# A change to a kernel

A Trainium2 kernel in Tile. Each change is traced through the code before it is run; then its result is given, and at the end why.

## The reference

~~~python
import jax, jax.numpy as jnp
from jax import lax
import numpy as np
D_MODEL = 2048
BATCH = 1
SEQ = 256
DEPTH = 1
N_HEADS = 16
HEAD_DIM = 128
D_LIN = N_HEADS * HEAD_DIM
CONV_QKV = 4
CHUNK = 64
POOL_WINDOWS = (2, 4, 8, 16)
N_POOL_GROUPS = len(POOL_WINDOWS)
D_POOL = D_MODEL
POOL_GROUP_DIM = D_POOL // N_POOL_GROUPS
D_FF = 5632
CONV_FFN = 3
EPS = 1e-6
D_IN_PROJ = 4 * D_LIN + 2 * N_HEADS + D_POOL + 2 * D_MODEL
kernel_name = "hybrid_gdn_pool_convglu_trunk"
def rmsnorm(x, w):
    xf = x.astype(jnp.float32)
    y = xf * lax.rsqrt(jnp.mean(xf * xf, axis=-1, keepdims=True) + EPS)
    return (y * w.astype(jnp.float32)).astype(x.dtype)
def l2norm(x):
    xf = x.astype(jnp.float32)
    return xf * lax.rsqrt(jnp.sum(xf * xf, axis=-1, keepdims=True) + EPS)
def causal_dwconv(x, w):
    width = w.shape[0]
    seq = x.shape[1]
    xp = jnp.pad(x, ((0, 0), (width - 1, 0), (0, 0)))
    y = xp[:, 0:seq] * w[0]
    for j in range(1, width):
        y = y + xp[:, j:j + seq] * w[j]
    return y
def gated_delta_rule(q, k, v, g, beta):
    f32 = jnp.float32
    q, k, v, g, beta = (t.astype(f32) for t in (q, k, v, g, beta))
    bsz, seq, nh, dk = q.shape
    dv = v.shape[-1]
    pad = (-seq) % CHUNK
    if pad:
        q, k, v = (jnp.pad(t, ((0, 0), (0, pad), (0, 0), (0, 0))) for t in (q, k, v))
        g, beta = (jnp.pad(t, ((0, 0), (0, pad), (0, 0))) for t in (g, beta))
    n_chunks = (seq + pad) // CHUNK
    def to_chunks(t):
        return t.reshape(bsz, n_chunks, CHUNK, nh, t.shape[-1]).transpose(0, 3, 1, 2, 4)
    q, k, v = to_chunks(q), to_chunks(k), to_chunks(v)
    g = g.reshape(bsz, n_chunks, CHUNK, nh).transpose(0, 3, 1, 2)
    beta = beta.reshape(bsz, n_chunks, CHUNK, nh).transpose(0, 3, 1, 2)
    g = jnp.cumsum(g, axis=-1)
    tril = jnp.tril(jnp.ones((CHUNK, CHUNK), dtype=bool))
    strict = jnp.tril(jnp.ones((CHUNK, CHUNK), dtype=bool), k=-1)
    diff = g[..., :, None] - g[..., None, :]
    decay = jnp.exp(jnp.where(tril, diff, -jnp.inf))
    k_beta = k * beta[..., None]
    v_beta = v * beta[..., None]
    lmat = jnp.where(strict, jnp.einsum('bhnid,bhnjd->bhnij', k_beta, k) * decay, 0.0)
    amat = lmat + jnp.eye(CHUNK, dtype=f32)
    rhs = jnp.concatenate([v_beta, k_beta * jnp.exp(g)[..., None]], axis=-1)
    sol = lax.linalg.triangular_solve(amat, rhs, left_side=True, lower=True, unit_diagonal=True)
    u_val = sol[..., :dv]
    w_cum = sol[..., dv:]
    attn_intra = jnp.einsum('bhnid,bhnjd->bhnij', q, k) * decay
    q_decay = q * jnp.exp(g)[..., None]
    k_to_end = k * jnp.exp(g[..., -1:] - g)[..., None]
    chunk_decay = jnp.exp(g[..., -1])
    xs = tuple(jnp.moveaxis(t, 2, 0) for t in (u_val, w_cum, q_decay, attn_intra, k_to_end, chunk_decay))
    def step(state, inp):
        u_c, w_c, qd_c, at_c, ke_c, dec_c = inp
        v_new = u_c - jnp.einsum('bhcd,bhdv->bhcv', w_c, state)
        o_c = jnp.einsum('bhcd,bhdv->bhcv', qd_c, state) + jnp.einsum('bhij,bhjv->bhiv', at_c, v_new)
        state = state * dec_c[..., None, None] + jnp.einsum('bhcd,bhcv->bhdv', ke_c, v_new)
        return state, o_c
    state0 = jnp.zeros((bsz, nh, dk, dv), dtype=f32)
    _, o = lax.scan(step, state0, xs)
    o = o.transpose(1, 0, 3, 2, 4).reshape(bsz, n_chunks * CHUNK, nh, dv)
    return o[:, :seq]
def causal_multiscale_pool(u):
    seq = u.shape[1]
    uf = u.astype(jnp.float32)
    cs = jnp.pad(jnp.cumsum(uf, axis=1), ((0, 0), (1, 0), (0, 0), (0, 0)))
    t = jnp.arange(seq)
    outs = []
    for gi, win in enumerate(POOL_WINDOWS):
        hi = cs[:, 1:, gi]
        lo = cs[:, jnp.maximum(t + 1 - win, 0), gi]
        cnt = jnp.minimum(t + 1, win).astype(jnp.float32)
        outs.append((hi - lo) / cnt[None, :, None])
    pooled = jnp.stack(outs, axis=2)
    return (pooled - uf).astype(u.dtype)
def setup_inputs(seed: int = 0) -> dict:
    key = jax.random.key(seed)
    ks = jax.random.split(key, 20)
    f32 = jnp.float32
    def nrm(k, shape, scale):
        return jax.random.normal(k, shape, f32) * scale
    def gain(k, shape):
        return 1.0 + 0.02 * jax.random.normal(k, shape, f32)
    x = jax.random.normal(ks[0], (BATCH, SEQ, D_MODEL), f32)
    a_init = jax.random.uniform(ks[4], (DEPTH, N_HEADS), f32, 1.0, 16.0)
    dt = jnp.exp(jax.random.uniform(ks[5], (DEPTH, N_HEADS), f32, np.log(1e-3), np.log(1e-1)))
    dt_bias = dt + jnp.log(-jnp.expm1(-dt))
    return {
        "x": x,
        "norm_mix_w": gain(ks[1], (DEPTH, D_MODEL)),
        "w_in": nrm(ks[2], (DEPTH, D_MODEL, D_IN_PROJ), D_MODEL ** -0.5),
        "conv_qkv_w": nrm(ks[3], (DEPTH, CONV_QKV, 3 * D_LIN), CONV_QKV ** -0.5),
        "a_log": jnp.log(a_init),
        "dt_bias": dt_bias,
        "gdn_norm_w": gain(ks[6], (DEPTH, HEAD_DIM)),
        "pool_w": nrm(ks[7], (DEPTH, N_POOL_GROUPS, POOL_GROUP_DIM, POOL_GROUP_DIM), POOL_GROUP_DIM ** -0.5),
        "pool_scale": gain(ks[8], (DEPTH, D_POOL)),
        "w_out": nrm(ks[9], (DEPTH, D_MODEL, D_MODEL), D_MODEL ** -0.5),
        "norm_ffn_w": gain(ks[10], (DEPTH, D_MODEL)),
        "w_up": nrm(ks[11], (DEPTH, D_MODEL, 2 * D_FF), D_MODEL ** -0.5),
        "conv_ffn_w": nrm(ks[12], (DEPTH, CONV_FFN, D_FF), CONV_FFN ** -0.5),
        "conv_ffn_b": nrm(ks[13], (DEPTH, D_FF), 0.02),
        "w_down": nrm(ks[14], (DEPTH, D_FF, D_MODEL), D_FF ** -0.5),
        "norm_final_w": gain(ks[15], (D_MODEL,)),
    }
def reference(x, norm_mix_w, w_in, conv_qkv_w, a_log, dt_bias, gdn_norm_w, pool_w, pool_scale,
              w_out, norm_ffn_w, w_up, conv_ffn_w, conv_ffn_b, w_down, norm_final_w):
    bsz, seq, _ = x.shape
    splits = np.cumsum([D_LIN, D_LIN, D_LIN, D_LIN, N_HEADS, N_HEADS, D_POOL, D_MODEL]).tolist()
    for l in range(DEPTH):
        h = rmsnorm(x, norm_mix_w[l])
        proj = jnp.einsum('bsd,de->bse', h, w_in[l])
        q, k, v, z, b_raw, a_raw, p_in, g_a, g_b = jnp.split(proj, splits, axis=-1)
        qkv = jax.nn.silu(causal_dwconv(jnp.concatenate([q, k, v], axis=-1), conv_qkv_w[l]))
        q, k, v = jnp.split(qkv, 3, axis=-1)
        q = l2norm(q.reshape(bsz, seq, N_HEADS, HEAD_DIM)) * (HEAD_DIM ** -0.5)
        k = l2norm(k.reshape(bsz, seq, N_HEADS, HEAD_DIM))
        v = v.reshape(bsz, seq, N_HEADS, HEAD_DIM)
        beta = jax.nn.sigmoid(b_raw.astype(jnp.float32))
        g_log = -jnp.exp(a_log[l].astype(jnp.float32)) * jax.nn.softplus(
            a_raw.astype(jnp.float32) + dt_bias[l].astype(jnp.float32))
        o = gated_delta_rule(q, k, v, g_log, beta).astype(x.dtype)
        o = rmsnorm(o, gdn_norm_w[l]) * jax.nn.silu(z.reshape(bsz, seq, N_HEADS, HEAD_DIM))
        y_a = o.reshape(bsz, seq, D_LIN)
        pooled = causal_multiscale_pool(p_in.reshape(bsz, seq, N_POOL_GROUPS, POOL_GROUP_DIM))
        y_b = jnp.einsum('bsgc,gcd->bsgd', pooled, pool_w[l]).reshape(bsz, seq, D_POOL) * pool_scale[l]
        mixed = jax.nn.sigmoid(g_a) * y_a + jax.nn.sigmoid(g_b) * y_b
        x = x + jnp.einsum('bsd,de->bse', mixed, w_out[l])
        h = rmsnorm(x, norm_ffn_w[l])
        gate, up = jnp.split(jnp.einsum('bsd,df->bsf', h, w_up[l]), 2, axis=-1)
        gate = causal_dwconv(gate, conv_ffn_w[l]) + conv_ffn_b[l]
        x = x + jnp.einsum('bsf,fd->bsd', jax.nn.gelu(gate, approximate=False) * up, w_down[l])
    return rmsnorm(x, norm_final_w)
_drawn_inputs = setup_inputs
def setup_inputs(seed=0):
    import zlib
    import numpy as np
    out = dict(_drawn_inputs(seed))
    spreads = {}
    factors = {'norm_mix_w': 3.73,
     'gdn_norm_w': 26.761,
     'pool_scale': 22.147,
     'norm_ffn_w': 15.191,
     'conv_ffn_b': 21.378,
     'norm_final_w': 7.545}
    for name, (base, spread) in spreads.items():
        noise = np.random.default_rng([zlib.crc32(name.encode()), seed]).standard_normal(out[name].shape)
        drawn = base * np.exp(spread * noise) if base else spread * noise
        out[name] = __import__('jax').numpy.asarray(drawn.astype(out[name].dtype))
    for name, factor in factors.items():
        out[name] = (out[name] * factor).astype(out[name].dtype)
    return out
~~~

## The kernel

This version passes the check below.

~~~python
from contextlib import ExitStack
import concourse.bass as bass
import concourse.tile as tile
from concourse import bass_utils, mybir
from concourse._compat import with_exitstack
F32 = mybir.dt.float32
F32R = mybir.dt.float32r
I32 = mybir.dt.int32
AF = mybir.ActivationFunctionType
ALU = mybir.AluOpType
P = 128
S = 256
D = 2048
NH = 16
KD = D // P
DFF = 5632
KF = DFF // P
EPS = 1e-6
WINDOWS = (2, 4, 8, 16)
PAD = 16
C_Q, C_K, C_V, C_Z = 0, 2048, 4096, 6144
C_B, C_P, C_GA, C_GB = 8192, 8224, 10272, 12320
B0 = 32
NR = P // B0
AHEAD = 2
WAIT = 5
@with_exitstack
def kernel_body(
    ctx: ExitStack,
    tc: tile.TileContext,
    x: bass.AP,
    norm_mix_w: bass.AP,
    w_in: bass.AP,
    conv_qkv_w: bass.AP,
    a_log: bass.AP,
    dt_bias: bass.AP,
    gdn_norm_w: bass.AP,
    pool_w: bass.AP,
    pool_scale: bass.AP,
    w_out: bass.AP,
    norm_ffn_w: bass.AP,
    w_up: bass.AP,
    conv_ffn_w: bass.AP,
    conv_ffn_b: bass.AP,
    w_down: bass.AP,
    norm_final_w: bass.AP,
    out: bass.AP,
):
    nc = tc.nc
    mm = nc.tensor.matmul
    cpool = ctx.enter_context(tc.tile_pool(name="cpool", bufs=1))
    big = ctx.enter_context(tc.tile_pool(name="big", bufs=1))
    wpool = ctx.enter_context(tc.tile_pool(name="wpool", bufs=3))
    dpool = ctx.enter_context(tc.tile_pool(name="dram", bufs=2, space=bass.MemoryType.DRAM))
    psm = ctx.enter_context(tc.tile_pool(name="psm", bufs=2, space=bass.MemoryType.PSUM))
    psg = ctx.enter_context(tc.tile_pool(name="psg", bufs=4, space=bass.MemoryType.PSUM))
    cnt = [0]
    def nm(s):
        cnt[0] += 1
        return f"{s}_{cnt[0]}"
    def pg(shape=(P, 512)):
        return psg.tile(list(shape), F32, tag="g", name=nm("psg"))
    def cols(w, base, nk):
        return [w[c * 256 : (c + 1) * 256, base : base + 512].rearrange("(k p) f -> p k f", p=P)
                for c in range(nk // 2)]
    srcs = []
    for g in range(4):
        for base in (C_K, C_Q, C_V, C_P, C_GB):
            srcs += cols(w_in[0], base + 512 * g, KD)
            if g == 0 and base == C_K:
                srcs += [w_in[0, c * 1024 : (c + 1) * 1024, C_B : C_B + P].rearrange("(k p) f -> p k f", p=P)
                         for c in range(2)]
        srcs += cols(pool_w[0, g], 0, 4)
        for base in (C_Z, C_GA):
            srcs += cols(w_in[0], base + 512 * g, KD)
    for c in range(4):
        srcs += cols(w_out[0], 512 * c, KD)
    for c in range(DFF // 512):
        srcs += cols(w_up[0], 512 * c, KD) + cols(w_up[0], DFF + 512 * c, KD)
    for c in range(4):
        srcs += cols(w_down[0], 512 * c, KF)
    made = []
    taken = [0]
    def weights():
        begin(taken[0] + AHEAD + 1)
        taken[0] += 1
        return made[taken[0] - 1]
    def begin(n):
        while len(made) < min(len(srcs), n):
            src = srcs[len(made)]
            shape = list(src.shape)
            raw = wpool.tile(shape, F32, tag="raw", name=nm("raw"), bufs=4)
            nc.sync.dma_start(raw, src)
            hi = wpool.tile(shape, F32R, tag="whi", name=nm("whi"))
            nc.scalar.copy(hi, raw)
            lo = wpool.tile(shape, F32R, tag="wlo", name=nm("wlo"))
            nc.vector.tensor_tensor(lo, raw, hi.bitcast(F32), op=ALU.subtract)
            made.append((hi, lo))
    side_work = [iter(())]
    def side():
        next(side_work[0], None)
    def drain():
        for _ in side_work[0]:
            pass
    def gemm_b(rh, rl, nk):
        ps = psm.tile([P, 4, S], F32, tag="m", name=nm("psm"))
        for c in range(nk // 2):
            hi, lo = weights()
            for kk in range(2):
                k = 2 * c + kk
                for f in range(4):
                    w = hi[:, kk, f * P : (f + 1) * P]
                    mm(ps[:, f, :], w, rh(k), start=(k == 0 and f % 2 == 0), stop=False,
                       skip_group_check=True)
                    mm(ps[:, f, :], w, rl(k), start=False, stop=False, skip_group_check=True)
                for f in range(4):
                    mm(ps[:, f, :], lo[:, kk, f * P : (f + 1) * P], rh(k), start=False,
                       stop=(k == nk - 1), skip_group_check=True)
                side()
        return ps
    def gemm_a(lh, ll, nk):
        ps = psm.tile([P, 2, 512], F32, tag="m", name=nm("psm"))
        for c in range(nk // 2):
            hi, lo = weights()
            for kk in range(2):
                k = 2 * c + kk
                for t in range(2):
                    mm(ps[:, t, :], lh(k, t), hi[:, kk, :], start=(k == 0), stop=False)
                    mm(ps[:, t, :], ll(k, t), hi[:, kk, :], start=False, stop=False)
                    mm(ps[:, t, :], lh(k, t), lo[:, kk, :], start=False, stop=(k == nk - 1))
                side()
        return ps
    ones = cpool.tile([P, P], F32, name="ones")
    nc.gpsimd.memset(ones, 1.0)
    ident = cpool.tile([P, P], F32, name="ident")
    nc.gpsimd.affine_select(ident, ones, pattern=[[-1, P]], compare_op=ALU.is_equal, fill=0.0, base=0,
                            channel_multiplier=1)
    epsx = cpool.tile([P, 2], F32, name="epsx")
    nc.gpsimd.memset(epsx, -0.5)
    def mtile(i, shape, dt, name):
        return big.tile(shape, dt, tag=f"m{i}", name=name)
    mix = tc.tile_pool(name="mix", bufs=1)
    mp = mix.__enter__()
    nmrows = mp.tile([KD, P], F32, tag="w1", name="nmrows")
    nc.scalar.dma_start(nmrows, norm_mix_w[0].rearrange("(r p) -> r p", p=P))
    x0 = []
    for c in range(4):
        xc = mtile(c, [P, 2, 512], F32, f"x0_{c}")
        nc.sync.dma_start(xc, x[0, :, c * 512 : (c + 1) * 512].rearrange("(t p) d -> p t d", p=P))
        x0.append(xc)
        begin(c + 1)
    nmw = cpool.tile([P, KD], F32, name="nmw")
    pv = pg()
    nc.tensor.transpose(pv[:, :KD], nmrows, ident[:KD, :KD])
    nc.vector.tensor_copy(nmw, pv[:, :KD])
    xhi = big.tile([P, KD, S], F32R, tag="xhi", name="xhi")
    xlo = big.tile([P, KD, S], F32R, tag="xlo", name="xlo")
    for k2 in range(KD // 2):
        pt = pg([P, 2, S])
        for kk in range(2):
            k = 2 * k2 + kk
            for t in range(2):
                nc.tensor.transpose(pt[:, kk, t * P : (t + 1) * P], x0[k // 4][:, t, (k % 4) * P : (k % 4 + 1) * P],
                                    ident)
        for kk in range(2):
            k = 2 * k2 + kk
            nc.scalar.activation(xhi[:, k, :], pt[:, kk, :], AF.Copy, scale=nmw[:, k : k + 1])
            nc.vector.scalar_tensor_tensor(xlo[:, k, :], pt[:, kk, :], nmw[:, k : k + 1], xhi[:, k, :].bitcast(F32),
                                           op0=ALU.mult, op1=ALU.subtract)
    def xh(k):
        return xhi[:, k, :]
    def xl(k):
        return xlo[:, k, :]
    ps_k0 = gemm_b(xh, xl, KD)
    NV = 16 + 16 + 1 + KF
    V_PS, V_FFN, V_GDN, V_CB = 0, 16, 32, 33
    vrows = mp.tile([NV, P], F32, tag="th", name="vrows")
    for off, n, src in ((V_PS, 16, pool_scale), (V_FFN, 16, norm_ffn_w), (V_GDN, 1, gdn_norm_w), (V_CB, KF, conv_ffn_b)):
        nc.scalar.dma_start(vrows[off : off + n, :], src[0].rearrange("(r p) -> r p", p=P))
    cqrows = mp.tile([96, 2, P], F32, tag="cy", bufs=2, name="cqrows")
    nc.scalar.dma_start(cqrows, conv_qkv_w.rearrange("o j (r p) -> (o j r) p", p=P)
                        .rearrange("(a q) p -> q a p", a=2))
    cfrows = mp.tile([66, 2, P], F32, tag="cy", bufs=2, name="cfrows")
    nc.scalar.dma_start(cfrows, conv_ffn_w.rearrange("o j (r p) -> (o j r) p", p=P)
                        .rearrange("(a q) p -> q a p", a=2))
    alb = cpool.tile([P, NH], F32, name="alb")
    nc.scalar.dma_start(alb, a_log[0].partition_broadcast(P))
    dtb = cpool.tile([P, NH], F32, name="dtb")
    nc.scalar.dma_start(dtb, dt_bias[0].partition_broadcast(P))
    vec = cpool.tile([P, NV], F32, name="vec")
    pv = pg()
    nc.tensor.transpose(pv[:, :NV], vrows, ident[:NV, :NV])
    nc.vector.tensor_copy(vec, pv[:, :NV])
    cqw = cpool.tile([P, 192], F32, name="cqw")
    pv = pg()
    for a in range(2):
        nc.tensor.transpose(pv[:, a * 96 : (a + 1) * 96], cqrows[:, a, :], ident[:96, :96])
    nc.vector.tensor_scalar(cqw, pv[:, :192], 0.5, None, op0=ALU.mult)
    cfw = cpool.tile([P, 132], F32, name="cfw")
    pv = pg()
    for a in range(2):
        nc.tensor.transpose(pv[:, a * 66 : (a + 1) * 66], cfrows[:, a, :], ident[:66, :66])
    nc.vector.tensor_copy(cfw, pv[:, :132])
    psh = cpool.tile([P, 16], F32, name="psh")
    nc.vector.tensor_scalar(psh, vec[:, V_PS : V_PS + 16], 0.5, None, op0=ALU.mult)
    gw4 = cpool.tile([P, 1], F32, name="gw4")
    nc.vector.tensor_scalar(gw4, vec[:, V_GDN : V_GDN + 1], 0.25, None, op0=ALU.mult)
    def rstd_rows(ssq, dst):
        ms = cpool.tile([P, 2], F32, name=nm("ms"))
        nc.vector.tensor_scalar(ms, ssq, 1.0 / D, EPS, op0=ALU.mult, op1=ALU.add)
        rs = cpool.tile([P, 2], F32, name=nm("rs"))
        nc.gpsimd.tensor_tensor(rs, ms, epsx, op=ALU.pow)
        if dst is None:
            return rs
        pr = pg()
        for t in range(2):
            dg = cpool.tile([P, P], F32, tag="diag", bufs=2, name=nm("diag"))
            nc.vector.tensor_scalar(dg, ident, rs[:, t : t + 1], None, op0=ALU.mult)
            mm(pr[:, t * P : (t + 1) * P], ones, dg, start=True, stop=True)
        nc.vector.tensor_copy(dst, pr[:, :S])
        return rs
    ssq4 = cpool.tile([P, 2, 4], F32, tag="ssq4", name="ssq4a")
    for c in range(4):
        for t in range(2):
            junk = cpool.tile([P, 512], F32, tag="sqj", name=nm("junk"))
            nc.scalar.activation(junk, x0[c][:, t, :], AF.Square, accum_out=ssq4[:, t, c : c + 1])
    ssq = cpool.tile([P, 2], F32, name="ssq")
    nc.vector.tensor_reduce(ssq, ssq4, axis=mybir.AxisListType.X, op=ALU.add)
    rb1 = cpool.tile([P, S], F32, tag="rb", name="rb1")
    rstd_rows(ssq, rb1)
    rb4 = rb1.unsqueeze(1).to_broadcast([P, 4, S])
    tri1 = mp.tile([P, 2, P], F32, name="tri1")
    nc.gpsimd.affine_select(tri1[:, 0, :], ones, pattern=[[1, P]], compare_op=ALU.is_ge, fill=0.0, base=0,
                            channel_multiplier=-1)
    nc.gpsimd.tensor_copy(tri1[:, 1, :], ones)
    low = mp.tile([P, P], F32, name="low")
    nc.gpsimd.affine_select(low, ones, pattern=[[-1, P]], compare_op=ALU.is_gt, fill=0.0, base=0,
                            channel_multiplier=1)
    onesr = mp.tile([P, P], F32R, name="onesr")
    nc.vector.tensor_copy(onesr, ones)
    lowr = mp.tile([P, P], F32R, name="lowr")
    nc.vector.tensor_copy(lowr, low)
    def same_block(b, name, tag):
        e = mp.tile([P, P // b, b], F32, tag=tag, name=name)
        o3 = ones.rearrange("p (n b) -> p n b", b=b)
        nc.gpsimd.affine_select(e, o3, pattern=[[-b, P // b], [0, b]], compare_op=ALU.is_ge, fill=0.0,
                                base=0, channel_multiplier=1)
        nc.gpsimd.affine_select(e, e, pattern=[[b, P // b], [0, b]], compare_op=ALU.is_ge, fill=0.0,
                                base=b - 1, channel_multiplier=-1)
        return e
    eb = same_block(B0, "eb", "eb")
    idb = mp.tile([P, 8, B0], F32, name="idb")
    for cq in range(4):
        pr = slice(32 * cq, 32 * cq + 32)
        nc.gpsimd.affine_select(idb[pr], ones[pr, 0:1].unsqueeze(2).to_broadcast([32, 8, B0]),
                                pattern=[[-1, 8], [1, B0]], compare_op=ALU.is_equal, fill=0.0, base=-8 * cq,
                                channel_multiplier=0)
    tio = mp.tile([P, PAD], F32, name="tio")
    nc.gpsimd.iota(tio, pattern=[[1, PAD]], base=1, channel_multiplier=0, allow_small_or_imprecise_dtypes=True)
    icnt = mp.tile([P, 4, PAD], F32, name="icnt")
    for g, w in enumerate(WINDOWS):
        nc.vector.tensor_scalar(icnt[:, g, :], tio, float(w), None, op0=ALU.min)
    nc.vector.reciprocal(icnt, icnt)
    pba = pg([P, S])
    for c in range(2):
        hi, lo = weights()
        for kk in range(8):
            k = 8 * c + kk
            mm(pba, hi[:, kk, :], xhi[:, k, :], start=(k == 0), stop=False)
            mm(pba, hi[:, kk, :], xlo[:, k, :], start=False, stop=False)
            mm(pba, lo[:, kk, :], xhi[:, k, :], start=False, stop=(k == KD - 1))
    bat = mp.tile([32, S], F32, tag="u", name="bat")
    nc.vector.tensor_tensor(bat, pba[:32, :], rb1[:32, :], op=ALU.mult)
    pbt = pg([P, 2, 32])
    for t in range(2):
        nc.tensor.transpose(pbt[:, t, :], bat[:, t * P : (t + 1) * P], ident[:32, :32])
    beta = mp.tile([P, 2, NH], F32, name="beta")
    nc.scalar.activation(beta, pbt[:, :, 0:NH], AF.Tanh, scale=0.5)
    nc.vector.tensor_scalar(beta, beta, 0.5, 0.5, op0=ALU.mult, op1=ALU.add)
    av = mp.tile([P, 2, NH], F32, name="av")
    nc.vector.tensor_tensor(av, pbt[:, :, NH : 2 * NH], dtb.unsqueeze(1).to_broadcast([P, 2, NH]), op=ALU.add)
    na = mp.tile([P, 2, NH], F32, name="na")
    nc.vector.tensor_scalar(na, av, -1.0, None, op0=ALU.mult)
    nc.vector.tensor_tensor(na, na, av, op=ALU.min)
    uu = mp.tile([P, 2, NH], F32, name="uu")
    nc.scalar.activation(uu, na, AF.Exp)
    s1 = mp.tile([P, 2, NH], F32, name="s1")
    nc.vector.tensor_scalar(s1, uu, 2.0, None, op0=ALU.add)
    nc.vector.reciprocal(s1, s1)
    nc.vector.tensor_tensor(s1, s1, uu, op=ALU.mult)
    s2 = mp.tile([P, 2, NH], F32, name="s2")
    nc.vector.tensor_tensor(s2, s1, s1, op=ALU.mult)
    lp = mp.tile([P, 2, NH], F32, name="lp")
    nc.vector.tensor_scalar(lp, s2, 2.0 / 19.0, 2.0 / 17.0, op0=ALU.mult, op1=ALU.add)
    for n in (15, 13, 11, 9, 7, 5, 3, 1):
        nc.vector.tensor_tensor(lp, lp, s2, op=ALU.mult)
        nc.vector.tensor_scalar(lp, lp, 2.0 / n, None, op0=ALU.add)
    nc.vector.tensor_tensor(lp, lp, s1, op=ALU.mult)
    nc.vector.tensor_scalar(av, av, 0.0, None, op0=ALU.max)
    nc.vector.tensor_tensor(lp, lp, av, op=ALU.add)
    ea = mp.tile([P, NH], F32, name="ea")
    nc.scalar.activation(ea, alb, AF.Exp)
    nc.vector.tensor_scalar(ea, ea, -1.0, None, op0=ALU.mult)
    glog = mp.tile([P, 2, NH], F32, name="glog")
    nc.vector.tensor_tensor(glog, lp, ea.unsqueeze(1).to_broadcast([P, 2, NH]), op=ALU.mult)
    ghi = mp.tile([P, 2, NH], F32R, name="ghi")
    nc.vector.tensor_copy(ghi, glog)
    glo = mp.tile([P, 2, NH], F32, name="glo")
    nc.vector.tensor_tensor(glo, glog, ghi.bitcast(F32), op=ALU.subtract)
    half = mp.tile([P, 2, 1], F32, name="half")
    nc.gpsimd.memset(half, 0.5)
    mhi = []
    mlo = []
    def conv_silu(ps, kind, g, dst):
        gs = mp.tile([P, 4, S], F32, tag="th", name=nm("cgs"))
        nc.vector.tensor_tensor(gs, ps, rb4, op=ALU.mult)
        y = mp.tile([P, 4, S], F32, tag="cy", bufs=2, name=nm("cy"))
        for f in range(4):
            r = kind * 16 + 4 * g + f
            def w(j):
                return cqw[:, j * 48 + r : j * 48 + r + 1]
            nc.scalar.activation(y[:, f, :], gs[:, f, :], AF.Copy, scale=w(3))
            for j in (2, 1, 0):
                s = 3 - j
                nc.vector.scalar_tensor_tensor(y[:, f, s:], gs[:, f, : S - s], w(j), y[:, f, s:],
                                               op0=ALU.mult, op1=ALU.add)
        th = mp.tile([P, 4, S], F32, tag="th", name=nm("th"))
        nc.scalar.activation(th, y, AF.Tanh)
        nc.vector.scalar_tensor_tensor(dst, th, 1.0, y, op0=ALU.add, op1=ALU.mult)
    def gdn(g, kq, vT, res):
        ga0 = mp.tile([P, 4, 512], F32, tag="ga0", name=nm("ga0"))
        ga1 = mp.tile([P, 4, 256], F32, tag="ga1", name=nm("ga1"))
        vt = mp.tile([P, 2, 4, P], F32, tag="vt", name=nm("vt"))
        ssk = mp.tile([P, 2, 4], F32, tag="ssk", name=nm("ssk"))
        nk = mp.tile([P, 2, 4], F32, tag="nk", name=nm("nk"))
        sj = mp.tile([P, 2, 4], F32, tag="sj", name=nm("sj"))
        dec0 = mp.tile([P, 4, S], F32, tag="dec0", name=nm("dec0"))
        dec1 = mp.tile([P, 4, P], F32, tag="dec1", name=nm("dec1"))
        for hp in range(2):
            h0 = 2 * hp
            rx = []
            for part, gp in (("h", ghi.bitcast(F32)), ("l", glo)):
                r0 = mp.tile([P, 2, 2, P], F32R, tag="r0" + part, name=nm("r0"))
                r1 = mp.tile([P, 2, P], F32R, tag="r1" + part, name=nm("r1"))
                for i in range(2):
                    hh = 4 * g + h0 + i
                    nc.vector.tensor_scalar(r0[:, i], tri1, gp[:, 0, hh : hh + 1], None, op0=ALU.mult)
                    nc.vector.tensor_scalar(r1[:, i], tri1[:, 0, :], gp[:, 1, hh : hh + 1], None, op0=ALU.mult)
                rx.append((r0, r1))
            yield
            pd0 = pg([P, 2, S])
            pd1 = pg([P, 2, P])
            for n, (r0, r1) in enumerate(rx):
                mm(pd0, lowr, r0, start=(n == 0), stop=False, skip_group_check=True)
                mm(pd1, lowr, r1, start=(n == 0), stop=(n == 1), skip_group_check=True)
            for n, (r0, r1) in enumerate(rx):
                mm(pd0[:, :, P:S], onesr, r1, start=False, stop=(n == 1), skip_group_check=True)
            nc.scalar.activation(dec0[:, h0 : h0 + 2, :], pd0, AF.Exp)
            nc.scalar.activation(dec1[:, h0 : h0 + 2, :], pd1, AF.Exp)
            for d in (dec0[:, h0 : h0 + 2, 0:P], dec1[:, h0 : h0 + 2, :]):
                nc.gpsimd.affine_select(d, d, pattern=[[0, 2], [1, P]], compare_op=ALU.is_ge, fill=0.0, base=0,
                                        channel_multiplier=-1)
            yield
        for hp in range(2):
            h0 = 2 * hp
            hs = slice(h0, h0 + 2)
            grams = []
            for h in (h0, h0 + 1):
                pg0 = pg()
                mm(pg0, kq[:, h, 0, 0:P], kq[:, h, :, :], start=True, stop=True)
                pg1 = pg([P, 2, P])
                mm(pg1, kq[:, h, 0, P:S], kq[:, h, :, P:S], start=True, stop=True)
                jk = mp.tile([P, P], F32, tag="jk", name=nm("jk"))
                for t, src in ((0, pg0[:, 0:P]), (1, pg1[:, 0, :])):
                    nc.vector.tensor_tensor_reduce(jk, src, ident, scale=1.0, scalar=0.0, op0=ALU.mult,
                                                   op1=ALU.add, accum_out=ssk[:, t, h : h + 1])
                grams.append((pg0, pg1))
                yield
            nc.vector.tensor_scalar(ssk[:, :, hs], ssk[:, :, hs], EPS, None, op0=ALU.add)
            nc.gpsimd.tensor_tensor(nk[:, :, hs], ssk[:, :, hs], half.to_broadcast([P, 2, 2]), op=ALU.pow)
            nc.vector.reciprocal(sj[:, :, hs], ssk[:, :, hs])
            nc.vector.tensor_tensor(sj[:, :, hs], sj[:, :, hs], beta[:, :, 4 * g + h0 : 4 * g + h0 + 2], op=ALU.mult)
            for h in (h0, h0 + 1):
                pg0, pg1 = grams[h - h0]
                nc.vector.scalar_tensor_tensor(ga0[:, h, :].rearrange("p (a s) -> p a s", a=2),
                                               pg0.rearrange("p (a s) -> p a s", a=2), sj[:, 0, h : h + 1],
                                               dec0[:, h, :].unsqueeze(1).to_broadcast([P, 2, S]),
                                               op0=ALU.mult, op1=ALU.mult)
                nc.vector.scalar_tensor_tensor(ga1[:, h, :].rearrange("p (a s) -> p a s", a=2),
                                               pg1, sj[:, 1, h : h + 1],
                                               dec1[:, h, :].unsqueeze(1).to_broadcast([P, 2, P]),
                                               op0=ALU.mult, op1=ALU.mult)
                yield
        def lt(h, t):
            return ga0[:, h, 0:P] if t == 0 else ga1[:, h, 0:P]
        cd = mp.tile([P, 2, 2, 2, B0], F32, tag="cd", name=nm("cd"))
        for r in range(NR):
            rs = slice(B0 * r, B0 * (r + 1))
            for t, gt in ((0, ga0), (1, ga1)):
                nc.gpsimd.tensor_copy(cd[rs, :, t], gt[rs, :, rs].rearrange("p (a i) c -> p a i c", a=2))
        cdd = dpool.tile([8, P, B0], F32, tag="cdd", name=nm("cdd"))
        nc.sync.dma_start(cdd.rearrange("q p i -> p q i"), cd.rearrange("p a t i c -> p (a t i) c"))
        lb = mp.tile([P, B0, B0], F32, tag="T", name=nm("lb"))
        for cq in range(4):
            nc.sync.dma_start(lb[32 * cq : 32 * cq + 32], cdd.rearrange("q (r j) i -> (q r) j i", j=B0))
        yield
        for h in (0, 1):
            pvt = pg([P, 2, P])
            for t in range(2):
                nc.tensor.transpose(pvt[:, t, :], vT[:, h, t * P : (t + 1) * P], ident)
            for t in range(2):
                nc.scalar.activation(vt[:, t, h, :], pvt[:, t, :], AF.Copy, scale=nk[:, t, h : h + 1])
            yield
        for h in (2, 3):
            yield
            pvt = pg([P, 2, P])
            for t in range(2):
                nc.tensor.transpose(pvt[:, t, :], vT[:, h, t * P : (t + 1) * P], ident)
            for t in range(2):
                nc.scalar.activation(vt[:, t, h, :], pvt[:, t, :], AF.Copy, scale=nk[:, t, h : h + 1])
        for _ in range(WAIT):
            yield
        tb = mp.tile([P, 8, B0], F32, tag="tb", name=nm("tb"))
        tmp = mp.tile([P, 8, B0], F32, tag="tmp", name=nm("tmp"))
        nc.vector.tensor_copy(tb, idb)
        for j in range(B0 - 1):
            tv = tmp[:, :, j + 1 :]
            nc.vector.tensor_tensor(tv, lb[:, j, j + 1 :].unsqueeze(1).to_broadcast([P, 8, B0 - 1 - j]),
                                    tb[:, :, j : j + 1].to_broadcast([P, 8, B0 - 1 - j]), op=ALU.mult)
            nc.vector.tensor_tensor(tb[:, :, j + 1 :], tb[:, :, j + 1 :], tv, op=ALU.subtract)
            if j % 3 == 2:
                yield
        tbd = dpool.tile([32, 4, 8 * B0], F32, tag="tbd", name=nm("tbd"))
        for cq in range(4):
            nc.sync.dma_start(tbd[:, cq], tb[32 * cq : 32 * cq + 32].rearrange("p c i -> p (c i)"))
        tct = mp.tile([P, 8, B0], F32, tag="r1l", name=nm("tct"))
        nc.sync.dma_start(tct, tbd.rearrange("(q r) a (c i) -> q (r a c) i", q=8, i=B0).rearrange("q p i -> p q i"))
        for _ in range(WAIT + 1):
            yield
        tcm = mp.tile([P, 8, B0], F32, tag="r1h", name=nm("tcm"))
        nc.vector.transpose(tcm.rearrange("p q c -> p (q c)"), tct.rearrange("p q c -> p (q c)"))
        Ta = mp.tile([P, 8, P], F32, tag="T", name=nm("T"))
        TTa = mp.tile([P, 8, P], F32, tag="TT", name=nm("TT"))
        for hf in range(2):
            for tc_, dst in ((tcm, Ta), (tct, TTa)):
                qs = slice(4 * hf, 4 * hf + 4)
                nc.gpsimd.tensor_tensor(dst[:, qs].rearrange("p q (r c) -> p q r c", c=B0),
                                        tc_[:, qs].unsqueeze(2).to_broadcast([P, 4, NR, B0]),
                                        eb.unsqueeze(1).to_broadcast([P, 4, NR, B0]), op=ALU.mult)
            yield
        probs = [(t, i) for t in range(2) for i in range(2)]
        T = [Ta[:, 4 * hp : 4 * hp + 4].rearrange("p (t i) c -> p t i c", t=2) for hp in range(2)]
        TT = [TTa[:, 4 * hp : 4 * hp + 4].rearrange("p (t i) c -> p t i c", t=2) for hp in range(2)]
        U = []
        for hp in range(2):
            pu = pg([P, 2, 2, P])
            for t, i in probs:
                mm(pu[:, t, i, :], lt(2 * hp + i, t), T[hp][:, t, i, :], start=True, stop=True)
            u = mp.tile([P, 2, 2, P], F32, tag="U", bufs=2, name=nm("U"))
            nc.scalar.copy(u, pu)
            U.append(u)
            yield
        for hp in range(2):
            px = pg([P, 2, 2, P])
            for t, i in probs:
                mm(px[:, t, i, :], TT[hp][:, t, i, :], U[hp][:, t, i, :], start=True, stop=True)
            for o in (0, 64):
                nc.vector.tensor_scalar(T[hp][o + 32 : o + 64, :, :, o : o + 32],
                                        px[o + 32 : o + 64, :, :, o : o + 32], -1.0, None, op0=ALU.mult)
            yield
        for hp in range(2):
            pt = pg([P, 2, 2, P])
            for t, i in probs:
                nc.tensor.transpose(pt[:, t, i, :], T[hp][:, t, i, :], ident)
            nc.scalar.copy(TT[hp], pt)
            yield
        lo, up = slice(0, 64), slice(64, 128)
        U = []
        for hp in range(2):
            pu = pg([P, 2, 2, 64])
            for t, i in probs:
                mm(pu[up, t, i, :], lt(2 * hp + i, t)[lo, up], T[hp][lo, t, i, lo], start=True, stop=True)
            u = mp.tile([P, 2, 2, 64], F32, tag="U", bufs=2, name=nm("U"))
            nc.scalar.copy(u[up], pu[up])
            U.append(u)
        yield
        for hp in range(2):
            px = pg([P, 2, 2, 64])
            for t, i in probs:
                mm(px[lo, t, i, :], U[hp][up, t, i, :], TT[hp][up, t, i, up], start=True, stop=True)
            nc.vector.tensor_scalar(TT[hp][lo, :, :, up], px[lo], -1.0, None, op0=ALU.mult)
        yield
        w1 = mp.tile([P, 4, P], F32, tag="w1", name=nm("w1"))
        w2 = mp.tile([P, 4, P], F32, tag="w2", name=nm("w2"))
        pw = pg([P, 4, P])
        for h in range(4):
            mm(pw[:, h, :], TT[h // 2][:, 0, h % 2, :], vt[:, 0, h, :], start=True, stop=True)
        nc.scalar.copy(w1, pw)
        yield
        pr = pg([P, 4, P])
        for h in range(4):
            mm(pr[:, h, :], ga0[:, h, P : 2 * P], w1[:, h, :], start=True, stop=True)
        nc.vector.tensor_tensor(vt[:, 1], vt[:, 1], pr, op=ALU.subtract)
        yield
        pw = pg([P, 4, P])
        for h in range(4):
            mm(pw[:, h, :], TT[h // 2][:, 1, h % 2, :], vt[:, 1, h, :], start=True, stop=True)
        nc.scalar.copy(w2, pw)
        yield
        on = mp.tile([P, 4, S], F32, tag="dec0", name=nm("on"))
        ro = mp.tile([P, 2, 4], F32, tag="ro", name=nm("ro"))
        pos = []
        o2 = []
        for hp in range(2):
            hs = slice(2 * hp, 2 * hp + 2)
            po = pg([P, 2, S])
            for i in range(2):
                h = 2 * hp + i
                mm(po[:, i, :], w1[:, h, :], ga0[:, h, 256:512], start=(i == 0), stop=False,
                   skip_group_check=True)
                mm(po[:, i, P:S], w2[:, h, :], ga1[:, h, P : 2 * P], start=False, stop=True,
                   skip_group_check=True)
            q2 = kq[:, hs, 1, :]
            nc.gpsimd.tensor_tensor(q2, q2, q2, op=ALU.mult)
            nc.gpsimd.tensor_scalar(q2, q2, EPS * P, None, op0=ALU.mult)
            o2 = kq[:, hs, 0, :]
            nc.scalar.activation(o2, po, AF.Square, scale=float(P) ** -0.5)
            nc.gpsimd.tensor_tensor(o2, o2, q2, op=ALU.add)
            nc.scalar.copy(on[:, hs, :], po)
            yield
        yield
        pn = pg([P, 2, 4])
        for t in range(2):
            for h in range(4):
                mm(pn[:, t, h : h + 1], kq[:, h, 0, t * P : (t + 1) * P], ones[:, 0:1], start=True, stop=True)
        nc.vector.tensor_scalar(ro, pn, EPS * EPS * P, None, op0=ALU.add)
        nc.gpsimd.tensor_tensor(ro, ro, epsx[:, 0:1].unsqueeze(2).to_broadcast([P, 2, 4]), op=ALU.pow)
        row = dpool.tile([P, 8], F32, tag="row", name=nm("row"))
        nc.sync.dma_start(row, ro.rearrange("p t h -> p (t h)"))
        rob = mp.tile([P, 8 * P], F32, tag="T", name=nm("rob"))
        nc.sync.dma_start(rob, row.rearrange("k q -> (k q)").partition_broadcast(P))
        for _ in range(WAIT + 2):
            yield
        for hp in range(2):
            oh = on[:, 2 * hp : 2 * hp + 2, :].rearrange("p i (t k) -> p i t k", t=2)
            rv = rob.rearrange("p (k t h) -> p h t k", t=2, h=4)[:, 2 * hp : 2 * hp + 2]
            nc.gpsimd.tensor_tensor(oh, oh, rv, op=ALU.mult)
        res.append(on)
    for g in range(4):
        kq = mp.tile([P, 4, 2, S], F32, tag="kq", bufs=1, name=nm("kq"))
        vT = mp.tile([P, 4, S], F32, tag="vT", bufs=1, name=nm("vT"))
        for kind, dst in ((1, kq[:, :, 0, :]), (0, kq[:, :, 1, :]), (2, vT)):
            ps = ps_k0 if kind == 1 and g == 0 else gemm_b(xh, xl, KD)
            conv_silu(ps, kind, g, dst)
        res = []
        side_work[0] = gdn(g, kq, vT, res)
        win = WINDOWS[g]
        ps = gemm_b(xh, xl, KD)
        phi = mp.tile([P, 4, S], F32R, tag="phi", name=nm("phi"))
        plo = mp.tile([P, 4, S], F32R, tag="plo", name=nm("plo"))
        for hf in range(2):
            fs = slice(2 * hf, 2 * hf + 2)
            u = mp.tile([P, 2, PAD + S], F32, tag="u", name=nm("u"))
            nc.gpsimd.memset(u[:, :, 0:PAD], 0.0)
            nc.vector.tensor_tensor(u[:, :, PAD:], ps[:, fs, :], rb4[:, fs, :], op=ALU.mult)
            src = u
            sh = 1
            k = 0
            while sh < win:
                nx = mp.tile([P, 2, PAD + S], F32, tag=f"ws{k % 2}", name=nm("ws"))
                if 2 * sh < win:
                    nc.gpsimd.memset(nx[:, :, 0:sh], 0.0)
                nc.gpsimd.tensor_tensor(nx[:, :, sh:], src[:, :, sh:], src[:, :, : PAD + S - sh], op=ALU.add)
                src = nx
                sh *= 2
                k += 1
            pl = mp.tile([P, 2, PAD + S], F32, tag=f"ws{k % 2}", name=nm("pl"))[:, :, PAD:]
            nc.gpsimd.tensor_scalar(pl, src[:, :, PAD:], 1.0 / win, None, op0=ALU.mult)
            nc.gpsimd.tensor_tensor(pl[:, :, 0:PAD], src[:, :, PAD : 2 * PAD],
                                    icnt[:, g, :].unsqueeze(1).to_broadcast([P, 2, PAD]), op=ALU.mult)
            nc.gpsimd.tensor_tensor(pl, pl, u[:, :, PAD:], op=ALU.subtract)
            nc.scalar.copy(phi[:, fs, :], pl)
            nc.vector.tensor_tensor(plo[:, fs, :], pl, phi[:, fs, :].bitcast(F32), op=ALU.subtract)
        ps = gemm_b(xh, xl, KD)
        tb = mp.tile([P, 4, S], F32, tag="th", name=nm("tb"))
        nc.vector.tensor_tensor(tb, ps, rb4, op=ALU.mult)
        nc.scalar.activation(tb, tb, AF.Tanh, scale=0.5)
        ps = gemm_b(lambda k: phi[:, k, :], lambda k: plo[:, k, :], 4)
        yb = mp.tile([P, 4, S], F32, tag="cy", bufs=2, name=nm("yb"))
        for f in range(4):
            nc.scalar.activation(yb[:, f, :], ps[:, f, :], AF.Copy, scale=psh[:, 4 * g + f : 4 * g + f + 1])
        nc.vector.scalar_tensor_tensor(yb, tb, 1.0, yb, op0=ALU.add, op1=ALU.mult)
        ps = gemm_b(xh, xl, KD)
        tz = mp.tile([P, 4, S], F32, tag="th", name=nm("tz"))
        sz = mp.tile([P, 4, S], F32, tag="cy", bufs=2, name=nm("sz"))
        nc.vector.tensor_tensor(sz, ps, rb4, op=ALU.mult)
        nc.scalar.activation(tz, sz, AF.Tanh, scale=0.5)
        nc.vector.scalar_tensor_tensor(sz, tz, 1.0, sz, op0=ALU.add, op1=ALU.mult)
        ps = gemm_b(xh, xl, KD)
        ta = mp.tile([P, 4, S], F32, tag="th", name=nm("ta"))
        nc.vector.tensor_tensor(ta, ps, rb4, op=ALU.mult)
        nc.scalar.activation(ta, ta, AF.Tanh, scale=0.5)
        nc.vector.scalar_tensor_tensor(sz, ta, 1.0, sz, op0=ALU.add, op1=ALU.mult)
        drain()
        nc.vector.scalar_tensor_tensor(sz, res[0], gw4, sz, op0=ALU.mult, op1=ALU.mult)
        nc.vector.tensor_tensor(sz, sz, yb, op=ALU.add)
        mh = mtile(g, [P, 4, S], F32R, f"mhi{g}")
        ml = mtile(4 + g, [P, 4, S], F32R, f"mlo{g}")
        nc.scalar.copy(mh, sz)
        nc.vector.tensor_tensor(ml, sz, mh.bitcast(F32), op=ALU.subtract)
        mhi.append(mh)
        mlo.append(ml)
    mix.__exit__(None, None, None)
    def at(tiles):
        return lambda k, t: tiles[k // 4][:, k % 4, t * P : (t + 1) * P]
    fp = ctx.enter_context(tc.tile_pool(name="ffn", bufs=1))
    xt = fp.tile([P, 2, D], F32, name="xt")
    nc.scalar.dma_start(xt, x[0].rearrange("(t p) d -> p t d", p=P))
    fhi = big.tile([P, KD, S], F32R, tag="xhi", name="fhi")
    flo = big.tile([P, KD, S], F32R, tag="xlo", name="flo")
    ssq4 = cpool.tile([P, 2, 4], F32, tag="ssq4", name="ssq4b")
    for c in range(4):
        ps = gemm_a(at(mhi), at(mlo), KD)
        xs = xt[:, :, c * 512 : (c + 1) * 512]
        nc.vector.tensor_tensor(xs, xs, ps, op=ALU.add)
        for t in range(2):
            jk = cpool.tile([P, 512], F32, tag="sqj", name=nm("sqj"))
            nc.scalar.activation(jk, xs[:, t, :], AF.Square, accum_out=ssq4[:, t, c : c + 1])
        for k2 in range(2):
            pt = pg([P, 2, S])
            for kk in range(2):
                k = 4 * c + 2 * k2 + kk
                for t in range(2):
                    nc.tensor.transpose(pt[:, kk, t * P : (t + 1) * P], xt[:, t, k * P : (k + 1) * P], ident)
            for kk in range(2):
                k = 4 * c + 2 * k2 + kk
                nw = vec[:, V_FFN + k : V_FFN + k + 1]
                nc.scalar.activation(fhi[:, k, :], pt[:, kk, :], AF.Copy, scale=nw)
                nc.vector.scalar_tensor_tensor(flo[:, k, :], pt[:, kk, :], nw, fhi[:, k, :].bitcast(F32),
                                               op0=ALU.mult, op1=ALU.subtract)
    ssq2 = cpool.tile([P, 2], F32, name="ssq2")
    nc.vector.tensor_reduce(ssq2, ssq4, axis=mybir.AxisListType.X, op=ALU.add)
    rb2 = cpool.tile([P, S], F32, tag="rb", name="rb2")
    rstd_rows(ssq2, rb2)
    hhi = []
    hlo = []
    rb2b = rb2.unsqueeze(1).to_broadcast([P, 4, S])
    for c in range(DFF // 512):
        ps = gemm_b(lambda k: fhi[:, k, :], lambda k: flo[:, k, :], KD)
        gs = fp.tile([P, 4, S], F32, tag="gs", bufs=2, name=nm("gs"))
        nc.vector.tensor_tensor(gs, ps, rb2b, op=ALU.mult)
        y = fp.tile([P, 4, S], F32, tag="y", name=nm("y"))
        for f in range(4):
            r = 4 * c + f
            nc.vector.tensor_scalar(y[:, f, :], gs[:, f, :], cfw[:, 2 * KF + r : 2 * KF + r + 1],
                                    vec[:, V_CB + r : V_CB + r + 1], op0=ALU.mult, op1=ALU.add)
            for j in (1, 0):
                s = 2 - j
                nc.vector.scalar_tensor_tensor(y[:, f, s:], gs[:, f, : S - s], cfw[:, j * KF + r : j * KF + r + 1],
                                               y[:, f, s:], op0=ALU.mult, op1=ALU.add)
        nc.scalar.activation(y, y, AF.Gelu)
        nc.gpsimd.tensor_tensor(y, y, rb2b, op=ALU.mult)
        ps = gemm_b(lambda k: fhi[:, k, :], lambda k: flo[:, k, :], KD)
        nc.vector.tensor_tensor(gs, ps, y, op=ALU.mult)
        if c < 4:
            hh = mtile(c, [P, 4, S], F32R, f"hhi{c}")
            hl = mtile(4 + c, [P, 4, S], F32R, f"hlo{c}")
        else:
            hh = fp.tile([P, 4, S], F32R, name=f"hhi{c}")
            hl = fp.tile([P, 4, S], F32R, name=f"hlo{c}")
        nc.scalar.copy(hh, gs)
        nc.vector.tensor_tensor(hl, gs, hh.bitcast(F32), op=ALU.subtract)
        hhi.append(hh)
        hlo.append(hl)
    nfin = big.tile([P, D], F32, tag="xhi", name="nfin")
    nc.scalar.dma_start(nfin, norm_final_w.partition_broadcast(P))
    ssq5 = cpool.tile([P, 2, 4], F32, name="ssq5")
    for c in range(4):
        ps = gemm_a(at(hhi), at(hlo), KF)
        xs = xt[:, :, c * 512 : (c + 1) * 512]
        nc.vector.tensor_tensor(xs, xs, ps, op=ALU.add)
        for t in range(2):
            jk = cpool.tile([P, 512], F32, tag="sqj", name=nm("sqj"))
            nc.scalar.activation(jk, xs[:, t, :], AF.Square, accum_out=ssq5[:, t, c : c + 1])
    ssq6 = cpool.tile([P, 2], F32, name="ssq6")
    nc.vector.tensor_reduce(ssq6, ssq5, axis=mybir.AxisListType.X, op=ALU.add)
    rs = rstd_rows(ssq6, None)
    for c in range(4):
        for t in range(2):
            xs = xt[:, t, c * 512 : (c + 1) * 512]
            nc.vector.scalar_tensor_tensor(xs, xs, rs[:, t : t + 1], nfin[:, c * 512 : (c + 1) * 512],
                                           op0=ALU.mult, op1=ALU.mult)
            nc.sync.dma_start(out[0, t * P : (t + 1) * P, c * 512 : (c + 1) * 512], xs)
_INS = ["x", "norm_mix_w", "w_in", "conv_qkv_w", "a_log", "dt_bias", "gdn_norm_w", "pool_w", "pool_scale",
        "w_out", "norm_ffn_w", "w_up", "conv_ffn_w", "conv_ffn_b", "w_down", "norm_final_w"]
_OUTS = [((1, 256, 2048), "float32")]
def kernel(**inputs):
    import numpy as _np
    import concourse.bacc as _bacc
    import concourse.tile as _tile
    from concourse import mybir as _mybir
    from concourse.bass_utils import run_bass_kernel_spmd as _run
    nc = _bacc.Bacc("TRN2", target_bir_lowering=False, num_devices=1)
    arrays, args = {}, []
    for name in _INS:
        a = _np.ascontiguousarray(inputs[name])
        if a.dtype.kind in "iu":
            a = a.astype(_np.int64)
        arrays[f"in_{name}_dram"] = a
        args.append(nc.dram_tensor(f"in_{name}_dram", a.shape, _mybir.dt.from_np(a.dtype), kind="ExternalInput").ap())
    for i, (shape, dtype) in enumerate(_OUTS):
        dt = _mybir.dt.from_np(_np.dtype(dtype))
        args.append(nc.dram_tensor(f"out_{i}_dram", shape, dt, kind="ExternalOutput").ap())
    with _tile.TileContext(nc, schedule_with_timeline_sim=True) as tc:
        kernel_body(tc, *args)
    r = _run(nc, [arrays], core_ids=[0])
    got = tuple(r.results[0][f"out_{i}_dram"] for i in range(len(_OUTS)))
    return got[0]
~~~

## The check

Each version is built for the chip and then run in the instruction-level simulator with its race detector on. The run must end, and the outputs must be finite and agree with the reference within bounds. A version can fail by a data race, a semaphore race, a deadlock, NaN or inf, wrong values, a read of memory that it has not written, or a refusal by the build. The simulator fills memory that was never written with NaN and refuses most reads of bytes that still belong to an earlier tile. Tile gives a tile its slot at its first write; tiles of one tag take their slots in the order in which the code first writes them, while other ready work may be reordered; a deadlock over slots is found when the kernel is built.

## Change 1, to the kernel above

~~~diff
--- before.py
+++ after.py
@@ -404,20 +404,6 @@
         for cq in range(4):
             nc.sync.dma_start(lb[32 * cq : 32 * cq + 32], cdd.rearrange("q (r j) i -> (q r) j i", j=B0))
         yield
-        for h in (0, 1):
-            pvt = pg([P, 2, P])
-            for t in range(2):
-                nc.tensor.transpose(pvt[:, t, :], vT[:, h, t * P : (t + 1) * P], ident)
-            for t in range(2):
-                nc.scalar.activation(vt[:, t, h, :], pvt[:, t, :], AF.Copy, scale=nk[:, t, h : h + 1])
-            yield
-        for h in (2, 3):
-            yield
-            pvt = pg([P, 2, P])
-            for t in range(2):
-                nc.tensor.transpose(pvt[:, t, :], vT[:, h, t * P : (t + 1) * P], ident)
-            for t in range(2):
-                nc.scalar.activation(vt[:, t, h, :], pvt[:, t, :], AF.Copy, scale=nk[:, t, h : h + 1])
         for _ in range(WAIT):
             yield
         tb = mp.tile([P, 8, B0], F32, tag="tb", name=nm("tb"))
@@ -435,7 +421,14 @@
             nc.sync.dma_start(tbd[:, cq], tb[32 * cq : 32 * cq + 32].rearrange("p c i -> p (c i)"))
         tct = mp.tile([P, 8, B0], F32, tag="r1l", name=nm("tct"))
         nc.sync.dma_start(tct, tbd.rearrange("(q r) a (c i) -> q (r a c) i", q=8, i=B0).rearrange("q p i -> p q i"))
-        for _ in range(WAIT + 1):
+        for h in range(4):
+            yield
+            pvt = pg([P, 2, P])
+            for t in range(2):
+                nc.tensor.transpose(pvt[:, t, :], vT[:, h, t * P : (t + 1) * P], ident)
+            for t in range(2):
+                nc.scalar.activation(vt[:, t, h, :], pvt[:, t, :], AF.Copy, scale=nk[:, t, h : h + 1])
+        for _ in range(WAIT - 3):
             yield
         tcm = mp.tile([P, 8, B0], F32, tag="r1h", name=nm("tcm"))
         nc.vector.transpose(tcm.rearrange("p q c -> p (q c)"), tct.rearrange("p q c -> p (q c)"))
@@ -550,10 +543,11 @@
         kq = mp.tile([P, 4, 2, S], F32, tag="kq", bufs=1, name=nm("kq"))
         vT = mp.tile([P, 4, S], F32, tag="vT", bufs=1, name=nm("vT"))
         for kind, dst in ((1, kq[:, :, 0, :]), (0, kq[:, :, 1, :]), (2, vT)):
+            if kind == 2:
+                res = []
+                side_work[0] = gdn(g, kq, vT, res)
             ps = ps_k0 if kind == 1 and g == 0 else gemm_b(xh, xl, KD)
             conv_silu(ps, kind, g, dst)
-        res = []
-        side_work[0] = gdn(g, kq, vT, res)
         win = WINDOWS[g]
         ps = gemm_b(xh, xl, KD)
         phi = mp.tile([P, 4, S], F32R, tag="phi", name=nm("phi"))
~~~

### Trace

1. Hunks in order.
- Hunk 1 removes the `vT` transposes and `vt` writes after the `lb` DMAs, with 4 yields. It touches `vT`, `vt`, `nk` and psg tag "g".
- Hunk 2 reinserts them after the `tct` DMA, one yield before each head, and shortens the wait from `WAIT + 1` = 6 to `WAIT - 3` = 2 yields.
- Hunk 3 creates the `gdn` generator before the v GEMM instead of after its `conv_silu`. This shifts where every `gdn` step is traced against the writes of `vT`, `kq`, and the tags "th", "cy" and "m".

2. Dependencies follow trace order, so each `gdn` segment must be placed against the main code. `gemm_b` calls `side()` once per k, which gives 16 calls for `KD`. Call n runs the code between yield n-1 and yield n. Yields in the new version:
- Decay loop: 2 per hp, Y1 to Y4.
- Gram loop: 2 + 2 per hp, Y5 to Y8 and Y9 to Y12.
- `cd` copies, `cdd` and `lb` DMAs: Y13.
- `range(WAIT)`: Y14 to Y18.
- Solve loop, j in 0..30, yielding at `j % 3 == 2`, so j = 2, 5, ..., 29: 10 yields, Y19 to Y28.
- j = 30, the `tbd` and `tct` DMAs, then the `yield` for h = 0: Y29.
- Transposes of h = 0, 1, 2 end at Y30, Y31, Y32. The transpose of h = 3 ends at Y33, and Y34 is the second wait.

3. Is `vT` read before it is written? The v GEMM supplies calls 1 to 16, which end at Y16, inside the first wait. `conv_silu(ps, kind, g, dst)` with `dst = vT` then traces `scalar_tensor_tensor(dst, th, 1.0, y, ...)` over all of `[P, 4, S]`. The first read, `transpose(pvt[:, t, :], vT[:, h, t * P : (t + 1) * P], ident)`, comes in call 30, inside the pool-input GEMM (calls 17 to 32). Head 3 is read in call 33, the first k of the g_b GEMM. All four reads follow the write by at least 13 calls. The old position would have put the first read at call 14, before the write, and hunk 1 removes it. No other line of `gdn` names `vT`.

4. Are the other inputs of calls 1 to 16 written in time? The grams read `kq[:, h, 0, 0:P]` and `kq[:, h, :, :]`. The loop order is kind 1, 0, 2, so both `conv_silu` calls that write `kq[:, :, 0, :]` and `kq[:, :, 1, :]` are traced before the generator's first step. `ghi`, `glo`, `beta`, `tri1`, `lowr`, `onesr` and `half` are written before the g loop.

5. Is `vt` complete before use, and `nk` before that? `nk[:, :, hs]` is written by the gpsimd `pow` in calls 7 and 11, and the `activation(... scale=nk[:, t, h : h + 1])` reads come in calls 30 to 33. Tag "nk" has one tile per g. The first reader of `vt` is `mm(pw[:, h, :], TT[...], vt[:, 0, h, :], ...)`. After Y34 come Y35 and Y36 (`Ta`/`TTa`), Y37 to Y42 (three hp loops), Y43 and Y44, so `pw` falls in call 45. All (t, h) slices of `vt` exist by call 33.

6. Is a stale generator or `res` possible? For g ≥ 1 the k and q GEMMs call `side()` on the previous generator, which `drain()` exhausted, so `next(..., None)` does nothing. `res` is rebound at `kind == 2` on every g and is visible after the loop. The remaining yields are Y45 to Y47, Y48 and Y49 (`po`), Y50, and Y51 to Y57. Calls available: 16 + 16 + 16 + 4 + 16 + 16 = 84. The tail and `res.append(on)` run in call 58, inside the z GEMM (calls 53 to 68), before `res[0]` is read.

7. Do slots deadlock in mp? `gdn` uses tags ga0, ga1, vt, ssk, nk, sj, dec0, dec1, r0h/r0l/r1h/r1l, jk, cd, T, tb, tmp, TT, U, w1, w2, ro. The main loop uses th, cy, kq, vT, phi, plo, u, ws0/ws1. The main `tb` has `tag="th"`, so it is separate from tag "tb". The two sets do not overlap.
- Tag T: `lb` is written in call 13 and last read in call 29. `Ta` is first written in call 35 and last read through the T views before `rob` is written in call 51. `rob` is last read in call 58.
- Tags r1l, r1h: the `r1` tiles are last read in call 4, `tct` is written in call 29 and `tcm` in call 35.
- Tag dec0: last read in call 12, and `on` is first written in call 48. `on` of g-1 is read by `scalar_tensor_tensor(sz, res[0], gw4, sz, ...)`, traced before the next g begins, so `dec0` in call 2 follows its release.
- Tag w1: `nmrows` was read in the prologue.
- `vT` of g is last read in call 33 and `kq` in call 51, ahead of the next g's writes.

Every first write follows, in trace order, the last read of the slot's earlier holder.

8. PSUM. Tag "g" has 4 slots of one bank. The gram loop holds four tiles at once (`pg0`, `pg1` for two heads), written in calls 5 and 6 and last read in calls 7 and 8. Could main code ask for a fifth in between? During calls 1 to 16 the main code is `gemm_b`, which uses only psm tag "m", and nothing in the g loop outside `gdn` calls `pg`. `pvt` is `[P, 2, P]` fp32, 1 KiB per partition, written by two transposes and read in the same call. Tag "m": the v GEMM's `ps` takes the slot the k result left, released by its `tensor_tensor(gs, ps, rb4)`. For g = 0 that is `ps_k0`, consumed at kind 1. Gram matmuls now interleave with an open v accumulation. The Trainium skill, PSUM — Partial Sum Buffer, states that a `first_mm` matmul clears bits only in the bank of its output, and two live tiles occupy different banks, so the v sums keep their bits.

9. Neighbours on the engines. The moved transposes sit on TensorE between k steps of a GEMM in another bank. The `vt` activations sit on ScalarE among the `scalar.copy(hi, raw)` calls and are the only readers of `pvt`. `nc.vector.transpose(tcm, tct)` still stands 6 yields after the `tct` DMA (4 + 2). The yields only space the trace, and the read of `tct` depends on that DMA through the tile itself. The removed block carried no manual waits. The v `conv_silu` now falls between Y16 and Y17 and touches th, cy and `vT` only. The pooling block falls between calls 32 and 33 and touches u, ws, phi and plo.

10. Space and values. No tile, tag or shape is added, and the arithmetic and the `weights()` order are unchanged, since `gdn` takes no weights.

11. Weighing. No fault was found in reads, slots or banks. The riskiest new access is the read of `vT[:, 0, ...]` by a generator that now starts before `vT` exists. It is closed by the count: the read is traced in call 30, while `scalar_tensor_tensor(dst, th, 1.0, y, ...)` writes `vT` after call 16. The version should pass.

Verdict before the run: it passes the check (chance of passing: 90 in 100).

### Result

The version passed the check.

## Why change 1 passed

A near version produced NaN or inf:

~~~text
NonfiniteError: psg_155_1238 has 16384 nan elements, 100%
~~~

From that version to this one:

~~~diff
--- before.py
+++ after.py
@@ -405,18 +405,4 @@
             nc.sync.dma_start(lb[32 * cq : 32 * cq + 32], cdd.rearrange("q (r j) i -> (q r) j i", j=B0))
         yield
-        for h in (0, 1):
-            pvt = pg([P, 2, P])
-            for t in range(2):
-                nc.tensor.transpose(pvt[:, t, :], vT[:, h, t * P : (t + 1) * P], ident)
-            for t in range(2):
-                nc.scalar.activation(vt[:, t, h, :], pvt[:, t, :], AF.Copy, scale=nk[:, t, h : h + 1])
-            yield
-        for h in (2, 3):
-            yield
-            pvt = pg([P, 2, P])
-            for t in range(2):
-                nc.tensor.transpose(pvt[:, t, :], vT[:, h, t * P : (t + 1) * P], ident)
-            for t in range(2):
-                nc.scalar.activation(vt[:, t, h, :], pvt[:, t, :], AF.Copy, scale=nk[:, t, h : h + 1])
         for _ in range(WAIT):
             yield
@@ -436,5 +422,12 @@
         tct = mp.tile([P, 8, B0], F32, tag="r1l", name=nm("tct"))
         nc.sync.dma_start(tct, tbd.rearrange("(q r) a (c i) -> q (r a c) i", q=8, i=B0).rearrange("q p i -> p q i"))
-        for _ in range(WAIT + 1):
+        for h in range(4):
+            yield
+            pvt = pg([P, 2, P])
+            for t in range(2):
+                nc.tensor.transpose(pvt[:, t, :], vT[:, h, t * P : (t + 1) * P], ident)
+            for t in range(2):
+                nc.scalar.activation(vt[:, t, h, :], pvt[:, t, :], AF.Copy, scale=nk[:, t, h : h + 1])
+        for _ in range(WAIT - 3):
             yield
         tcm = mp.tile([P, 8, B0], F32, tag="r1h", name=nm("tcm"))
~~~

The risk is `vT`. With `side_work[0] = gdn(g, kq, vT, res)` set at `kind == 2`, the generator runs its first 16 `side()` calls inside the v GEMM, before `conv_silu(ps, kind, g, dst)` writes `vT`. The deciding rule is how Tile tracks dependencies: a read is ordered only behind writes traced before it, so its place in the yield count decides.

Hunk 2 keeps it right. The first transpose of the `for h in range(4)` block follows 29 yields (4 + 8 + 1 + 5 + 10 + 1), so `transpose(pvt[:, t, :], vT[:, h, ...], ident)` runs in calls 30 to 33, after the write that follows call 16. `vt` is first read in call 45.

The near version keeps the block that hunk 1 removes. There `for h in (0, 1)` reads `vT` in calls 14 and 15, before the write. Heads 2 and 3 fall in calls 17 and 18 and are safe. For g = 0 `vT` is unwritten, hence NaN. The message counts 16384 = 128 × 128 elements, all NaN, in `psg_155`. Counting the `nm()` calls from the start gives that name to the `pvt` of head 0 for g = 0, made in call 14, and the count is that of one `pvt[:, t, :]` slice. The message does not name the instruction.

The original kernel has the same block, protected because `gdn` was created after the v `conv_silu`. Behaviour on the chip: not run.

The trace in hindsight. Step 3 decided it, on the yield count of step 2. It placed the first `vT` read in call 30 and foresaw that the old position reads in call 14, which fits the near version's NaN. The call numbers recount correctly.

Step 9 is false in one word: "touches th, cy and `vT` only". That `conv_silu` also reads `ps` (tag "m"), `rb4` and `cqw`. All three are written earlier in trace order, so the verdict stands.

Step 8's claim that live PSUM tiles occupy different banks rests on the allocator, which is not printed. The pass settles, for the simulator, the slot and bank questions of steps 7 and 8.

To carry over. When a generator of side work is started earlier, count its yields against the `side()` calls of the host loop. Check that each read of a tile the main code produces is traced after that tile's write.
